# GLU projection groups moved from single-bank accumulation to the two-bank hi/cross GEMM path

A Trainium2 kernel in raw Bass, reviewed for correctness before it was run.

## The reference

~~~python
import math
import jax, jax.numpy as jnp
from jax import lax
import numpy as np
D_MODEL = 2048
BATCH = 1
SEQ = 256
DEPTH = 2
PLE_DIM = 256
D_A = D_MODEL // 2
A_GROUPS = 8
CONV_A_WIDTH = 31
D_B = D_MODEL // 2
RG_HEADS = 8
RG_HEAD_DIM = D_B // RG_HEADS
CONV_B_WIDTH = 4
RG_C = 8.0
SB_HEADS = 16
SB_HEAD_DIM = D_MODEL // SB_HEADS
BLOCK_Q = 128
D_FF = 4 * D_MODEL
N_EVEN = (DEPTH + 1) // 2
N_ODD = DEPTH // 2
EPS = 1e-6
D_IN_REC = 2 * D_A + 2 * D_B
kernel_name = "hybrid_conformer_rglru_stickbreaking_trunk"
def rms_norm(x, g):
    xf = x.astype(jnp.float32)
    y = xf * lax.rsqrt(jnp.mean(xf * xf, axis=-1, keepdims=True) + EPS)
    return (y * g.astype(jnp.float32)).astype(x.dtype)
def layer_norm(x, g, b):
    xf = x.astype(jnp.float32)
    mu = jnp.mean(xf, axis=-1, keepdims=True)
    var = jnp.mean(jnp.square(xf - mu), axis=-1, keepdims=True)
    y = (xf - mu) * lax.rsqrt(var + EPS)
    return (y * g.astype(jnp.float32) + b.astype(jnp.float32)).astype(x.dtype)
def causal_depthwise_conv(x, w, b):
    k_width = w.shape[0]
    out = lax.conv_general_dilated(
        x, w[:, None, :].astype(x.dtype), window_strides=(1,), padding=[(k_width - 1, 0)],
        dimension_numbers=("NWC", "WIO", "NWC"), feature_group_count=x.shape[-1])
    return out + b
def rg_lru(x, w_a, b_a, w_x, b_x, lam):
    bsz, seq, ch = x.shape
    xh = x.reshape(bsz, seq, RG_HEADS, RG_HEAD_DIM)
    r = jax.nn.sigmoid(jnp.einsum("bshi,hij->bshj", xh, w_a).reshape(bsz, seq, ch) + b_a)
    i = jax.nn.sigmoid(jnp.einsum("bshi,hij->bshj", xh, w_x).reshape(bsz, seq, ch) + b_x)
    log_a = -RG_C * r.astype(jnp.float32) * jax.nn.softplus(-lam.astype(jnp.float32))
    a = jnp.exp(log_a)
    mult = jnp.sqrt(-jnp.expm1(2.0 * log_a))
    u = mult * (i * x).astype(jnp.float32)
    def combine(c1, c2):
        a1, u1 = c1
        a2, u2 = c2
        return a1 * a2, a2 * u1 + u2
    _, h = lax.associative_scan(combine, (a, u), axis=1)
    return h.astype(x.dtype)
def conv_recurrent_mixer(hn, w_in, conv_a_w, conv_a_b, ln_a_g, ln_a_b,
                         conv_b_w, conv_b_b, w_rg_a, b_rg_a, w_rg_x, b_rg_x, rg_lambda, w_out):
    u = hn @ w_in
    a_val, a_gate, xr, gr = jnp.split(u, [D_A, 2 * D_A, 2 * D_A + D_B], axis=-1)
    ya = a_val * jax.nn.sigmoid(a_gate)
    ya = causal_depthwise_conv(ya, conv_a_w, conv_a_b)
    ya = jax.nn.silu(layer_norm(ya, ln_a_g, ln_a_b))
    xr = causal_depthwise_conv(xr, conv_b_w, conv_b_b)
    yb = rg_lru(xr, w_rg_a, b_rg_a, w_rg_x, b_rg_x, rg_lambda) * jax.nn.gelu(gr)
    return jnp.concatenate([ya, yb], axis=-1) @ w_out
def stick_breaking_attention(q, k, v):
    bsz, nh, seq, dh = q.shape
    n_blocks = seq // BLOCK_Q
    scale = 1.0 / math.sqrt(dh)
    q_blocks = q.reshape(bsz, nh, n_blocks, BLOCK_Q, dh).transpose(2, 0, 1, 3, 4)
    key_pos = jnp.arange(seq)
    def one_block(args):
        q_blk, blk_idx = args
        z = jnp.einsum("bhqd,bhkd->bhqk", q_blk, k,
                       preferred_element_type=jnp.float32) * scale
        q_pos = blk_idx * BLOCK_Q + jnp.arange(BLOCK_Q)
        mask = key_pos[None, :] < q_pos[:, None]
        log_one_minus = jnp.where(mask, -jax.nn.softplus(z), 0.0)
        key_axis = log_one_minus.ndim - 1
        tail = lax.cumsum(log_one_minus, axis=key_axis, reverse=True) - log_one_minus
        log_w = jax.nn.log_sigmoid(z) + tail
        w = jnp.where(mask, jnp.exp(log_w), 0.0)
        return jnp.einsum("bhqk,bhkd->bhqd", w.astype(v.dtype), v)
    out = lax.map(one_block, (q_blocks, jnp.arange(n_blocks)))
    return out.transpose(1, 2, 0, 3, 4).reshape(bsz, nh, seq, dh)
def stick_breaking_mixer(hn, w_qkv, w_o):
    bsz, seq, _ = hn.shape
    qkv = hn @ w_qkv
    q, k, v = jnp.split(qkv, 3, axis=-1)
    to_heads = lambda t: t.reshape(bsz, seq, SB_HEADS, SB_HEAD_DIM).transpose(0, 2, 1, 3)
    o = stick_breaking_attention(to_heads(q), to_heads(k), to_heads(v))
    o = o.transpose(0, 2, 1, 3).reshape(bsz, seq, D_MODEL)
    return o @ w_o
def squared_relu_mlp(hn, w_up, w_down):
    return jnp.square(jax.nn.relu(hn @ w_up)) @ w_down
def setup_inputs(seed: int = 0) -> dict:
    key = jax.random.key(seed)
    ks = jax.random.split(key, 32)
    f32 = jnp.float32
    nrm = lambda k, shape, fan_in: jax.random.normal(k, shape, f32) * (fan_in ** -0.5)
    gain = lambda k, shape: 1.0 + 0.05 * jax.random.normal(k, shape, f32)
    small = lambda k, shape: 0.02 * jax.random.normal(k, shape, f32)
    a_c = jax.random.uniform(ks[16], (N_EVEN, D_B), f32, 0.9, 0.999)
    a0 = a_c ** (1.0 / RG_C)
    rg_lambda = jnp.log(a0) - jnp.log1p(-a0)
    return {
        "x": jax.random.normal(ks[0], (BATCH, SEQ, D_MODEL), f32),
        "p": jax.random.normal(ks[1], (DEPTH, BATCH, SEQ, PLE_DIM), f32),
        "norm_mix_g": gain(ks[2], (DEPTH, D_MODEL)),
        "norm_mlp_g": gain(ks[3], (DEPTH, D_MODEL)),
        "norm_ple_g": gain(ks[4], (DEPTH, D_MODEL)),
        "norm_f_g": gain(ks[5], (D_MODEL,)),
        "w_in_rec": nrm(ks[6], (N_EVEN, D_MODEL, D_IN_REC), D_MODEL),
        "conv_a_w": nrm(ks[7], (N_EVEN, CONV_A_WIDTH, D_A), CONV_A_WIDTH),
        "conv_a_b": small(ks[8], (N_EVEN, D_A)),
        "ln_a_g": gain(ks[9], (N_EVEN, D_A)),
        "ln_a_b": small(ks[10], (N_EVEN, D_A)),
        "conv_b_w": nrm(ks[11], (N_EVEN, CONV_B_WIDTH, D_B), CONV_B_WIDTH),
        "conv_b_b": small(ks[12], (N_EVEN, D_B)),
        "w_rg_a": nrm(ks[13], (N_EVEN, RG_HEADS, RG_HEAD_DIM, RG_HEAD_DIM), RG_HEAD_DIM),
        "b_rg_a": small(ks[14], (N_EVEN, D_B)),
        "w_rg_x": nrm(ks[15], (N_EVEN, RG_HEADS, RG_HEAD_DIM, RG_HEAD_DIM), RG_HEAD_DIM),
        "b_rg_x": small(ks[17], (N_EVEN, D_B)),
        "rg_lambda": rg_lambda,
        "w_out_rec": nrm(ks[18], (N_EVEN, D_A + D_B, D_MODEL), D_A + D_B),
        "w_qkv": nrm(ks[19], (N_ODD, D_MODEL, 3 * D_MODEL), D_MODEL),
        "w_o_attn": nrm(ks[20], (N_ODD, D_MODEL, D_MODEL), D_MODEL),
        "w_mlp_up": nrm(ks[21], (DEPTH, D_MODEL, D_FF), D_MODEL),
        "w_mlp_down": nrm(ks[22], (DEPTH, D_FF, D_MODEL), D_FF),
        "w_ple_proj": nrm(ks[23], (DEPTH, PLE_DIM, D_MODEL), PLE_DIM),
        "w_ple_gate": nrm(ks[24], (DEPTH, D_MODEL, D_MODEL), D_MODEL),
    }
def reference(x, p, norm_mix_g, norm_mlp_g, norm_ple_g, norm_f_g, w_in_rec, conv_a_w, conv_a_b,
              ln_a_g, ln_a_b, conv_b_w, conv_b_b, w_rg_a, b_rg_a, w_rg_x, b_rg_x, rg_lambda,
              w_out_rec, w_qkv, w_o_attn, w_mlp_up, w_mlp_down, w_ple_proj, w_ple_gate):
    h = x
    for i in range(DEPTH):
        j = i // 2
        hn = rms_norm(h, norm_mix_g[i])
        if i % 2 == 0:
            mix = conv_recurrent_mixer(hn, w_in_rec[j], conv_a_w[j], conv_a_b[j], ln_a_g[j], ln_a_b[j],
                                       conv_b_w[j], conv_b_b[j], w_rg_a[j], b_rg_a[j], w_rg_x[j],
                                       b_rg_x[j], rg_lambda[j], w_out_rec[j])
        else:
            mix = stick_breaking_mixer(hn, w_qkv[j], w_o_attn[j])
        h = h + mix
        h = h + squared_relu_mlp(rms_norm(h, norm_mlp_g[i]), w_mlp_up[i], w_mlp_down[i])
        gate = jax.nn.sigmoid(rms_norm(h, norm_ple_g[i]) @ w_ple_gate[i])
        h = h + (p[i] @ w_ple_proj[i]) * gate
    return rms_norm(h, norm_f_g)
_drawn_inputs = setup_inputs
def setup_inputs(seed=0):
    import zlib
    import numpy as np
    out = dict(_drawn_inputs(seed))
    spreads = {}
    factors = {'norm_ple_g': 7.326, 'conv_a_b': 3.157, 'ln_a_b': 6.832, 'b_rg_a': 52.824, 'b_rg_x': 29.04}
    for name, (base, spread) in spreads.items():
        noise = np.random.default_rng([zlib.crc32(name.encode()), seed]).standard_normal(out[name].shape)
        drawn = base * np.exp(spread * noise) if base else spread * noise
        out[name] = __import__('jax').numpy.asarray(drawn.astype(out[name].dtype))
    for name, factor in factors.items():
        out[name] = (out[name] * factor).astype(out[name].dtype)
    return out
~~~

## The kernel before

This version passed the check below.

Parts that the change does not touch are left out, as marked.

~~~python
from contextlib import ExitStack
import concourse.bass as bass
from concourse import mybir
P = 128
D = 2048
T = 256
DA = D // 2
DB = D // 2
CA = 31
CB = 4
DH = 128
NT = D // P
NG = D // T
NRAW = 4
NSPL = 8
EPS = 1e-6
PAD_A = CA - 1
PAD_B = CB - 1
XRP = PAD_B + T + 1
ALU = mybir.AluOpType
ACT = mybir.ActivationFunctionType
F32 = mybir.dt.float32
F32R = mybir.dt.float32r
AX_X = mybir.AxisListType.X
G_REC, C_REC = 0, 2
C_RG = 16
G_GLU, C_GLU = 8, 34
G_OUTB, C_OUTB = 16, 66
G_PLE0, C_PLE0 = 24, 82
G_OUTA, C_OUTA = 32, 87
G_MLP0, C_MLP0 = 40, 103
G_GATE0, C_GATE0 = 104, 359
G_QKV, C_QKV = 112, 391
# ... lines 34 to 37 left out
CHUNKS = 812
H_MLP0, H_GATE0, H_OUT1, H_MLP1, H_GATE1 = 0, 8, 16, 24, 32
POOL_TAPS = (8, 8, 14, 12)
NPROD = 11
# ... lines 42 to 52 left out
LAM_STEPS = 17
OUT_PIECES = ((0, 2), (2, 6), (6, 11), (11, 16))
SUMMED = tuple(k for k in range(C_GLU + 17, C_OUTB, 2) if (k - C_GLU - 17) % 8 < 6)
WHOLE_GROUPS = 5
WHOLE = range(C_OUTB, C_OUTB + 2 * WHOLE_GROUPS)
# ... lines 58 to 63 left out
GAIN = 0
CONV_A_W = GAIN + 7 * NT
CONV_A_B = CONV_A_W + 8 * CA
LN_G = CONV_A_B + 8
LN_B = LN_G + 8
CONV_B_W = LN_B + 8
CONV_B_B = CONV_B_W + 8 * CB
RG_BA = CONV_B_B + 8
RG_BX = RG_BA + 8
LAMBDA = RG_BX + 8
NPAR = LAMBDA + 8
def trunk(nc, xT, pT, par, w_in, w_rg_a, w_rg_x, w_out, w_qkv, w_o, w_up, w_down, w_proj, w_gate, outT):
    with ExitStack() as ctx:
        def sb(name, shape, dt=F32):
            return ctx.enter_context(nc.sbuf_tensor(name, shape, dt))
        def sem(name):
            return ctx.enter_context(nc.semaphore(name))
# ... lines 81 to 98 left out
        XA = sb("XA", [P, NT, 2, T], F32R)
        with nc.sbuf_tensor("glu", [P, 8, PAD_A + T], F32) as glu, \
                nc.sbuf_tensor("xrp", [P, 2, XRP], F32) as xrp, \
                nc.sbuf_tensor("rest", [P, 8 * 2 * T - 8 * (PAD_A + T) - 2 * XRP], F32) as rest, \
                nc.sbuf_tensor("rg", [P, 8, 2, T], F32) as rg:
            pass
        XB = sb("XB", [P, NT, 2, T], F32R)
        with nc.sbuf_tensor("qk0", [P, 2, 2, 2, T], F32R) as qk0, nc.sbuf_tensor("v0", [P, 2, 2, T], F32R) as v0, \
                nc.sbuf_tensor("te", [P, 2, 384], F32) as te:
            pass
        pp = sb("pp", [P, NT, T])
        with nc.sbuf_tensor("wrg", [P, 2, 4, 2, 256], F32R) as wrg:
            pass
        with nc.sbuf_tensor("mlt", [P, 8, T], F32) as mlt, nc.sbuf_tensor("dec", [P, 8, T], F32) as dec:
            pass
        with nc.sbuf_tensor("y", [P, 8, T], F32) as y, nc.sbuf_tensor("y2", [P, T], F32) as y2, \
                nc.sbuf_tensor("prod", [P, NPROD, T], F32) as prod, nc.sbuf_tensor("onesA", [P, P], F32) as onesA:
            pass
        with nc.sbuf_tensor("acc", [P, 2, D], F32) as acc:
# ... lines 118 to 123 left out
        ps = ctx.enter_context(nc.psum_tensor("ps", [P, 4, 512], F32))
        Z = ctx.enter_context(nc.psum_tensor("Z", [P, 2, 512], F32))
        O = ctx.enter_context(nc.psum_tensor("O", [P, 2, 512], F32))
# ... lines 127 to 148 left out
        sum_ready = sem("sum_ready")
        res_ready = sem("res_ready")
        sq_ready = sem("sq_ready")
        res_hi = sem("res_hi")
        sq_folded = sem("sq_folded")
        res_tiles = sem("res_tiles")
        nacc_clear = sem("nacc_clear")
        stat_ready = sem("stat_ready")
        root_ready = sem("root_ready")
        rstd_ready = sem("rstd_ready")
        up_relu = sem("up_relu")
        up_sq = sem("up_sq")
        up_hi = sem("up_hi")
        up_tiles = sem("up_tiles")
        gate_scaled = sem("gate_scaled")
        gate_sig = sem("gate_sig")
        gate_mul = sem("gate_mul")
        glu_sig = sem("glu_sig")
        glu_ready = sem("glu_ready")
        conv_step = sem("conv_step")
        pool_step = sem("pool_step")
        prod_ready = sem("prod_ready")
        ln_sum = sem("ln_sum")
        conv_taken = sem("conv_taken")
        xr_step = sem("xr_step")
        xr_hi = sem("xr_hi")
        xr_tiles = sem("xr_tiles")
        gr_scaled = sem("gr_scaled")
        gr_ready = sem("gr_ready")
        rg_done = sem("rg_done")
        rg_act = sem("rg_act")
        rg_vec = sem("rg_vec")
        ln_part = sem("ln_part")
        ln_stat = sem("ln_stat")
        ln_act = sem("ln_act")
        ln_vec = sem("ln_vec")
        qk_scaled = sem("qk_scaled")
# ... lines 186 to 198 left out
        w_ready = sem("w_ready")
        w_hi = sem("w_hi")
        w_split = sem("w_split")
        o_ready = sem("o_ready")
        o_hi = sem("o_hi")
        att_tiles = sem("att_tiles")
        out_scaled = sem("out_scaled")
        out_ready = sem("out_ready")
        stored = sem("stored")
        ple_done = sem("ple_done")
        yb_tiles = sem("yb_tiles")
        ya_tiles = sem("ya_tiles")
        lam_abs = sem("lam_abs")
        lam_exp = sem("lam_exp")
        lam_chain = sem("lam_chain")
        def counts(base, turns):
            return base > 0 or not isinstance(turns, int)
        def crossed(g):
            return g - sum(n for first, n in ((G_MLP0, 32), (G_GATE0, 32), (G_OUT1, 8), (G_GATE1, 32)) if g >= first)
        def lo_there(engine, m, it):
            if m in WHOLE:
                engine.wait_ge(chunk_used, m + 1)
            elif m in SUMMED:
                engine.wait_ge(lo_summed[m % NSPL], 16 * sums(m) + 16)
            elif counts(m + 1, it):
                engine.wait_ge(lo_ready, it * 8 + cuts(m + 1))
        def bcast(ap, n):
            return ap.unsqueeze(1).broadcast_to([P, n, ap.shape[-1]])
        def par_col(c):
            return params[:, bass.ds(c, 1)]
        def gain(n, t):
            return par_col(t + (GAIN + n * NT))
        block = ctx.enter_context(nc.Block())
        @block.sync
        def _(sp):
            def load(m, it, src):
                lo_there(sp, m - NRAW, it)
                sp.dma_start(raw[:, m % NRAW, :, :], src).then_inc(raw_landed[m % NRAW], 16)
            def load_group(m, it, w, col, row0=0, rows=(0, 4, 8, 12)):
                for j, r in enumerate(rows):
                    src = w[bass.ds(row0 + r * P, 4 * P), bass.ds(col, 256)]
                    load(m + j, it, src.rearrange("(t p) n -> p t n", p=P))
# ... lines 241 to 383 left out
        def _(pe):
# ... lines 385 to 390 left out
            def lo_product(b, m, q, o, x, kt, stop, tokens_out):
                c, w = slice(o * P, (o + 1) * P), spl[:, m % NSPL, :, :, :]
                if tokens_out:
                    return pe.matmul(ps[:, b + o, 0:256], x[:, kt, 1, c], w[:, q, 0, :], start=False, stop=stop)
                return pe.matmul(ps[:, b + o, 0:256], w[:, q, 1, c], x[:, kt, 0, :], start=False, stop=stop)
            def chunk(b, m, it, x, kt0, first, last, tokens_out=False, releases=1):
                lo_there(pe, m, it)
                for q in range(4):
                    for o in range(2):
                        hi_product(b, m, q, o, x, kt0 + q, first and q == 0, tokens_out)
                    for o in range(2):
                        mm = lo_product(b, m, q, o, x, kt0 + q, last and q == 3, tokens_out)
                mm.then_inc(chunk_used, releases)
            def whole(g, gi, m, it, x, tiles=None, sums=None):
                b = 2 * (g % 2)
# ... lines 406 to 410 left out
                    if tiles is not None:
                        pe.wait_ge(*tiles[j])
                    pe.wait_ge(hi_ready, it * 8 + halved(m + j + 1))
                    for q in range(4):
                        for o in range(2):
                            hi_product(b, m + j, q, o, x, 4 * j + q, j == 0 and q == 0, False)
                for j in range(4):
                    lo_there(pe, m + j, it)
                    for q in range(4):
                        for o in range(2):
                            mm = lo_product(b, m + j, q, o, x, 4 * j + q, j == 3 and q == 3, False)
                    mm.then_inc(chunk_used, 1)
            def three(g, o, w, x, start, stop):
                out = ps[:, g % 4, o * 256:(o + 1) * 256]
                pe.matmul(out, w[0], x[0], start=start, stop=False, skip_group_check=True)
                pe.matmul(out, w[0], x[1], start=False, stop=False, skip_group_check=True)
                return pe.matmul(out, w[1], x[0], start=False, stop=stop, skip_group_check=True)
            def small_gemm(g, m, x, tiles, rows, mid=None):
                pe.wait_ge(sum_ready, g - 1 if g == G_GLU else g - 2 if g - G_GLU < 3 else g - 3)
                for j, row in enumerate(rows):
                    if mid is not None and j == len(rows) // 2:
                        mid()
                    if tiles is not None:
                        pe.wait_ge(*tiles[j])
                    lo_there(pe, m + j, 0)
                    for q in range(4):
                        for o in range(2):
                            w = [spl[:, (m + j) % NSPL, q, k, o * P:(o + 1) * P] for k in range(2)]
                            mm = three(g, o, w, [x[:, row + q, k, :] for k in range(2)], j == 0 and q == 0 and o == 0,
                                       j == len(rows) - 1 and q == 3)
                    mm.then_inc(chunk_used, 1)
            def whole_weights(g, m, x):
                pe.wait_ge(sum_ready, g - 3)
                pe.wait_ge(rg_vec, 12)
                for j in range(2):
                    pe.wait_ge(raw_landed[(m + j) % NRAW], 16 * ((m + j) // NRAW + 1))
                    for q in range(4):
                        for o in range(2):
                            mm = pe.matmul(ps[:, g % 4, o * 256:(o + 1) * 256], raw[:, (m + j) % NRAW, q, o * P:(o + 1) * P],
                                           x[:, 4 * j + q, :], start=(j == 0 and q == 0 and o == 0),
                                           stop=(j == 1 and q == 3), skip_group_check=True)
                    mm.then_inc(chunk_used, 1)
            def gemm(g, gi, m, it, x, tiles=None, rows=(0, 4, 8, 12), tokens_out=False, mid=None, releases=1, sums=None):
                if sums is not None:
                    pe.wait_ge(sum_ready, sums)
                elif counts(g - 1, gi):
                    pe.wait_ge(sum_ready, gi + (g - 1))
                for j, row in enumerate(rows):
                    if mid is not None and j == len(rows) // 2:
                        mid()
                    if tiles is not None:
                        pe.wait_ge(*tiles[j])
                    chunk(2 * (g % 2), m + j, it, x, row, j == 0, j == len(rows) - 1, tokens_out,
                          releases if j == len(rows) - 1 else 1)
            def first_pair(g, m, x, tiles, stat=None, releases=1, mid=None, sums=None, mid_at=2):
                for j in range(4):
# ... lines 467 to 488 left out
            def ple(g, m, layer, units):
                for u in units:
# ... lines 491 to 500 left out
                    else:
                        mm.then_inc(chunk_used, 5)
            def scores(pr, i, s):
                pe.wait_ge(qk_split, i * 6 + (3 * pr + 2))
# ... lines 505 to 537 left out
            def down(s, m, it, hid, tiles, mid=None):
                b = 2 * s
                for c in range(8):
# ... lines 541 to 546 left out
                    for q in range(2):
                        for t in range(2):
                            x = [hid[:, 2 * c + q, k, t * P:(t + 1) * P] for k in range(2)]
                            for n, (xh, wh) in enumerate(((0, 0), (1, 0), (0, 1))):
                                mm = pe.matmul(ps[:, b + t, :], x[xh], w[:, 2 * q:2 * q + 2, wh, :],
                                               start=(c == 0 and q == 0 and n == 0), stop=(c == 7 and q == 1 and n == 2))
                    mm.then_inc(chunk_used, 1)
            def turn(g, hidx, i):
                pe.wait_ge(sum_ready, g + 56 + 2 * i + 2)
# ... lines 556 to 643 left out
            for q in range(4):
# ... lines 645 to 649 left out
                for o in range(2):
                    mm = lo_product(0, 0, q, o, XA, q, False, False)
            mm.then_inc(chunk_used, 1)
            for m in range(1, 8):
                if m % 2 == 0:
                    pe.wait_ge(res_tiles, m + 2)
                chunk(2 * (m % 2), m, 0, XA, m // 2 * 4, m == 1, m >= 6)
            def rg_head(pair, j):
# ... lines 658 to 666 left out
                                       stop=(a == 1 and n == 2), skip_group_check=True)
                mm.then_inc(rg_done, 1)
            gemm(G_REC + 2, 0, 8, 0, XA, mid=lambda: stats(0))
            gemm(G_REC + 3, 0, 12, 0, XA, releases=3)
            gemm(G_REC + 4, 0, C_REC + 16, 0, XA)
            pe.wait_ge(lo_ready, C_RG + 2)
            rg_head(0, 0)
            rg_head(0, 1)
            gemm(G_REC + 5, 0, C_REC + 20, 0, XA)
            rg_head(1, 0)
            rg_head(1, 1)
            gemm(G_REC + 6, 0, C_REC + 24, 0, XA)
            rg_head(2, 0)
            rg_head(2, 1)
            gemm(G_REC + 7, 0, C_REC + 28, 0, XA)
            rg_head(3, 0)
            rg_head(3, 1)
            rows = (0, 4, 8, 12)
            small_gemm(G_GLU, C_GLU, XA, None, rows)
            small_gemm(G_GLU + 1, C_GLU + 4, XA, None, rows)
            for g in range(2, 8):
                small_gemm(G_GLU + g, C_GLU + 4 * g, XA, None, rows)
            def channel_sum(pair):
                pe.wait_ge(conv_taken, 2 * pair + 2)
                for t in (2 * pair, 2 * pair + 1):
                    mm = pe.matmul(O[:, 0, 0:256], onesA[:, :], y[:, t, :], start=(t == 0), stop=(t == 7),
                                   skip_group_check=True)
                if pair == 3:
                    mm.then_inc(ln_stat, 1)
            def ln_square():
                pe.wait_ge(ln_part, 1)
                pe.matmul(Z[:, 0, 0:256], onesA[:, :], nacc[:, :], start=True, stop=True).then_inc(ln_stat, 1)
            for s in range(WHOLE_GROUPS):
                if 2 <= s < 5:
                    channel_sum(s - 2)
                whole_weights(G_OUTB + s, C_OUTB + 2 * s, pp)
            for s in range(WHOLE_GROUPS, NG):
                if s == 5:
                    channel_sum(3)
                small_gemm(G_OUTB + s, C_OUTB + 2 * s, XB, [(yb_tiles, 1), (yb_tiles, 2)], (8, 12),
                           (lambda: ln_square()) if s == 6 else None)
            ple(G_PLE0, C_PLE0, 0, range(8))
            for s in range(NG):
                small_gemm(G_OUTA + s, C_OUTA + 2 * s, XB, [(ya_tiles, 1), (ya_tiles, 2)], (0, 4))
            mlp(G_MLP0, C_MLP0, XA, XB, 8, 1, 0, H_MLP0)
            after_mlp(G_GATE0, C_GATE0, XA, 16, 2, (G_MLP0, H_MLP0))
            def pair(s, i, first):
                g, m = G_QKV + 3 * s, C_QKV + 12 * s
                if first:
                    first_pair(g, m, XB, after_res(24), lambda: stats(3, columns=True))
                else:
                    gemm(g, i * 6, m, i * 3, XB)
                    gemm(g + 1, i * 6, m + 4, i * 3, XB, mid=lambda: suffix_sums(s - 1, i))
                gemm(g + 2, i * 6, m + 8, i * 3, XB, tokens_out=True,
                     mid=None if first else lambda: values(s - 1, i, (s - 1) % 2))
                scores(s, i, s)
# ... lines 723 to 734 left out
        def _(act):
            def copy(out, in_, scale=1.0):
                return act.activation(out, in_, ACT.Copy, scale=scale)
            def split(m, it=0):
                if m < CHUNKS:
                    act.wait_ge(raw_landed[m % NRAW], it * (16 * 8 // NRAW) + 16 * (m // NRAW + 1))
                    if counts(m - NSPL + 1, it):
                        act.wait_ge(chunk_used, it * 8 + (m - NSPL + 1))
                    copy(spl[:, m % NSPL, :, 0, :], raw[:, m % NRAW, :, :]).then_inc(hi_ready, 1)
            def period(m, it, k=4):
                for q in range(k):
                    split(m + NSPL + q, it)
            def split_rg(j):
                m = C_RG + j
                act.wait_ge(raw_landed[m % NRAW], 16 * (m // NRAW + 1))
                copy(wrg[:, j, :, 0, :], raw[:, m % NRAW, :, :]).then_inc(hi_ready, 1)
            def take_cross(g, gi, ready):
                if counts(g, gi):
                    act.wait_ge(sum_ready, gi + g)
                act.wait_ge(*ready)
                b = 2 * (g % 2)
                copy(cross[:, :, :], ps[:, b:b + 2, 256:512]).then_inc(cross_copied, 1)
            def group_done(m, it):
                return chunk_used, it * 8 + (m + 4)
# ... lines 759 to 775 left out
            def squares(t0):
                act.activation(tv[:, :, :], h[:, bass.ds(t0, 2), :], ACT.Square).then_inc(sq_ready, 1)
            def res_his(t0, n, X):
                for j in range(2):
# ... lines 780 to 793 left out
            def up(g, gi, m, it, u, t0, hid, norm_n=None, first=False):
# ... lines 795 to 797 left out
                act.wait_ge(up_relu, u + 1)
                act.activation(tv[:, :, :], tv[:, :, :], ACT.Square).then_inc(up_sq, 1)
                act.wait_ge(up_sq, u + 1)
                copy(hid[:, bass.ds(t0, 2), 0, :], tv[:, :, :]).then_inc(up_hi, 1)
            def gate(g, gi, m, it, k, hidx, t0, n, X, norm_n=None, first=False, steps={}):
                group(g, gi, m, it, first, 2, steps)
# ... lines 804 to 807 left out
                act.wait_ge(gate_scaled, k + 1)
                act.activation(tv[:, :, :], tv[:, :, :], ACT.Sigmoid).then_inc(gate_sig, 1)
                if not first:
                    split(m + 3 + NSPL, it)
# ... lines 812 to 856 left out
            def last_gate(g, n):
                act.wait_ge(sum_ready, g)
                for o in range(2):
                    if o == 0:
                        act.wait_ge(half_done, 1)
                        copy(cross[:, 0, :], ps[:, 2 * (g % 2), 256:512]).then_inc(half_cross, 1)
                    act.wait_ge(half_scaled, o + 1)
                    act.activation(tv[:, o, :], tv[:, o, :], ACT.Sigmoid).then_inc(half_sig, 1)
                    if o == 1:
                        act.activation(lamc[:, 0:1], epsb[:, :], ACT.Sqrt)
# ... lines 867 to 869 left out
                    if o == 0:
                        act.activation(tv[:, 0, :], h[:, 14, :], ACT.Square).then_inc(half_sq, 1)
                    act.wait_ge(half_sq, o + 1)
                    act.activation(h[:, 14 + o, :], h[:, 14 + o, :], ACT.Identity,
# ... lines 874 to 903 left out
            def gelu_gate(c):
                act.wait_ge(gr_scaled, c + 1)
                act.activation(pp[:, bass.ds(c * 2 + 8, 2), :], tv[:, :, :], ACT.Gelu_apprx_tanh).then_inc(gr_ready, 1)
            def head_sigmoids(pair):
                act.wait_ge(rg_done, pair * 2 + 2)
# ... lines 909 to 913 left out
            def rec_pair(c):
# ... lines 915 to 936 left out
                else:
                    for q in range(4):
                        split(m + q)
                    take_cross(G_REC + 2 * c, 0, group_done(C_REC + 8 * c, 0))
                    for q in range(4, 6):
                        split(m + q)
                    head_sigmoids(0)
                    round_x(c)
                    for q in range(6, 8):
                        split(m + q)
                    take_cross(G_REC + 2 * c + 1, 0, group_done(C_REC + 8 * c + 4, 0))
                    gelu_gate(c)
            def rg_sqrt(half):
                act.activation(small[:, 3, 0:1], epsb[:, :], ACT.Sqrt)
                act.wait_ge(rg_vec, (2, 9)[half])
                v = mlt[:, 4 * half:4 * half + 4, :]
                act.activation(v, v, ACT.Sqrt).then_inc(rg_act, 1)
            def rg_exp(half):
                act.wait_ge(lam_chain, LAM_STEPS)
                act.wait_ge(rg_act, (2, 7)[half])
                for t in range(4 * half, 4 * half + 4):
                    r = act.activation(dec[:, t, :], rg[:, t, 0, :], ACT.Exp, scale=nlamc[:, t:t + 1])
                r.then_inc(rg_act, 1)
            def rg_tanh(half):
                for t in range(4 * half, 4 * half + 4):
                    r = act.activation(mlt[:, t, :], rg[:, t, 0, :], ACT.Tanh, scale=lamc[:, t:t + 1])
                r.then_inc(rg_act, 1)
            def glu_gate(c):
                act.wait_ge(sum_ready, G_GLU + 2 * c + 2)
                act.activation(tv[:, :, :], tv[:, :, :], ACT.Sigmoid).then_inc(glu_sig, 1)
            for m in range(8, 11):
                split(m)
            take_cross(G_REC, 0, (chunk_used, 7))
            for m in range(11, 14):
                split(m)
            take_cross(G_REC + 1, 0, (chunk_used, 8))
            for m in range(14, 16):
                split(m)
            norm(0)
            split_rg(0)
            split_rg(1)
            split(18)
            take_cross(G_REC + 2, 0, (chunk_used, 12))
            split(19)
            round_x(0)
            gelu_gate(0)
            for m in range(20, 24):
                split(m)
            round_x(1)
            split(24)
            take_cross(G_REC + 3, 0, (chunk_used, 16))
            split(25)
            gelu_gate(1)
            rec_pair(2)
            rec_pair(3)
            split(C_GLU + NSPL)
            rg_sqrt(1)
            split(C_GLU + NSPL + 1)
            split(C_GLU + NSPL + 2)
            split(C_GLU + NSPL + 3)
            split(C_GLU + NSPL + 4)
            split(C_GLU + NSPL + 5)
            glu_gate(0)
            split(C_GLU + NSPL + 6)
            split(C_GLU + NSPL + 7)
            def products(pair, a, b):
                act.wait_ge(glu_ready, pair + 1)
                for n in range(a, b):
                    j, g = CA - POOL_TAPS[pair] + n // 2, products_upto(pair) + n
                    t = 2 * pair + n % 2
                    if g >= NPROD:
                        act.wait_ge(pool_step, added_before(g - NPROD))
                    copy(prod[:, g % NPROD, :], glu[:, t, j:j + T], par_col(t * CA + (CONV_A_W + j))).then_inc(prod_ready, 1)
            def glu_pair(c):
                n = 2 * POOL_TAPS[c - 1]
                for q in range(8):
                    if c < 3:
                        split(C_GLU + NSPL + 8 * c + q)
                    if 1 <= q < 7:
                        products(c - 1, (q - 1) * n // 6, q * n // 6)
                    if c == 3 and q == 1:
                        act.wait_ge(rg_vec, 12)
                        copy(XB[:, 8:16, 0, :], pp[:, 0:8, :]).then_inc(rg_act, 1)
                glu_gate(c)
            act.wait_ge(rg_vec, 11)
            glu_pair(1)
            for c in range(2, 4):
                glu_pair(c)
            def ple_out(g, m, layer, units):
                for u in units:
                    if u == 0:
                        act.wait_ge(sum_ready, g)
                    act.wait_ge(*((ple_done, 7 * layer + u + 1) if u < 7 else (chunk_used, m + 5)))
                    copy(pp[:, 2 * u:2 * u + 2, :], ps[:, (g + u) % 4, :]).then_inc(sum_ready, 1)
            def ln_silu(k):
                act.wait_ge(ln_vec, 3 + k)
                for t in range(4 * k, 4 * k + 4):
# ... lines 1034 to 1089 left out
            def qkv(part, s, i, first=False):
# ... lines 1091 to 1107 left out
                out = vv[s][:, :, 0, :] if part == 2 else qk[s][:, part, :, 0, :]
                copy(out, tv[:, :, :]).then_inc(qk_hi, 1)
            for s in range(2):
                for part in range(3):
# ... lines 1112 to 1133 left out
        def _(dve):
# ... lines 1135 to 1159 left out
            def lo_of(X, t0, n, v):
                return dve.tensor_tensor(X[:, bass.ds(t0, n), 1, :], v, X[:, bass.ds(t0, n), 0, :].bitcast(F32),
                                         ALU.subtract)
            def take_sum(g, gi, out=None, ci=None):
                b = 2 * (g % 2)
                dve.wait_ge(cross_copied, (gi if ci is None else ci) + (crossed(g) + 1))
                dve.tensor_tensor(tv[:, :, :] if out is None else out, cross[:, :, :], ps[:, b:b + 2, 0:256],
                                  ALU.add).then_inc(sum_ready, 1)
            def scaled(g, gi, out, done):
                dve.wait_ge(sum_ready, gi + (g + 1))
                dve.tensor_tensor(out, tv[:, :, :], bcast(rB[:, :], 2), ALU.mult).then_inc(done, 1)
            def norm(n, columns=False):
                dve.wait_ge(root_ready, n + 1)
# ... lines 1173 to 1182 left out
            def fold(f):
                dve.wait_ge(sq_ready, f + 1)
                dve.tensor_tensor(tv[:, 0, :], tv[:, 0, :], tv[:, 1, :], ALU.add).then_inc(sq_folded, 1)
                dve.wait_ge(sq_folded, f * 2 + 1)
                dve.tensor_tensor(nacc[:, :], nacc[:, :], tv[:, 0, :], ALU.add).then_inc(sq_folded, 1)
                dve.wait_ge(sq_folded, f * 2 + 2)
            def res_los(f, t0, n, X):
# ... lines 1190 to 1195 left out
            def add_h(hidx, t0):
                ht = h[:, bass.ds(t0, 2), :]
                dve.tensor_tensor(ht, ht, tv[:, :, :], ALU.add).then_inc(res_ready, 1)
                dve.wait_ge(res_ready, hidx + 1)
            def residual(f, t0, n, X):
# ... lines 1201 to 1203 left out
            def up(g, gi, ci, m, it, u, t0, hid, norm_n=None, first=False):
# ... lines 1205 to 1210 left out
                dve.wait_ge(up_hi, u + 1)
                lo_of(hid, t0, 2, tv[:, :, :]).then_inc(up_tiles, 1)
                dve.wait_ge(up_tiles, u + 1)
            def proj(g, gi, m, it, hidx, t0, first=False, later=0, steps={}):
# ... lines 1215 to 1217 left out
            def collect(s, m, it, col, before, fresh):
                dve.wait_ge(chunk_used, it * 8 + (m + 8))
                if not fresh:
                    dve.wait_ge(sum_ready, before)
# ... lines 1222 to 1241 left out
            def gate(g, gi, m, it, k, f, hidx, t0, n, X, norm_n=None, first=False, steps={}):
# ... lines 1243 to 1249 left out
                dve.wait_ge(gate_sig, k + 1)
                dve.tensor_tensor(tv[:, :, :], tv[:, :, :], pp[:, bass.ds(t0, 2), :], ALU.mult).then_inc(gate_mul, 1)
                dve.wait_ge(gate_mul, k + 1)
                add_h(hidx, t0)
# ... lines 1254 to 1300 left out
            def last_gate(g, f):
                for o in range(2):
                    v, t, b = tv[:, o, :], 14 + o, 2 * (g % 2) + o
                    if o == 0:
                        dve.wait_ge(half_cross, 1)
                        dve.tensor_tensor(v, cross[:, 0, :], ps[:, b, 0:256], ALU.add).then_inc(half_step, 1)
                        dve.wait_ge(half_step, 1)
                        dve.tensor_tensor(v, v, rB[:, :], ALU.mult).then_inc(half_scaled, 1)
                    else:
                        dve.wait_ge(half_done, 2)
                        dve.tensor_tensor(v, ps[:, b, 0:256], rB[:, :], ALU.mult).then_inc(half_scaled, 1)
                    dve.wait_ge(half_sig, o + 1)
                    dve.tensor_tensor(v, v, pp[:, t, :], ALU.mult).then_inc(half_step, 1)
# ... lines 1314 to 1409 left out
            norm(0)
            dve.tensor_tensor(xr, xr, bcast(rB[:, :], 2), ALU.mult).then_inc(xr_step, 1)
            short_conv(0)
            dve.wait_ge(sum_ready, 2)
            dve.tensor_tensor(tv[:, :, :], tv[:, :, :], bcast(rB[:, :], 2), ALU.mult).then_inc(gr_scaled, 1)
            split_rg(0)
            split_rg(1)
# ... lines 1417 to 1420 left out
            dve.wait_ge(sum_ready, 3)
            dve.tensor_tensor(xr, xr, bcast(rB[:, :], 2), ALU.mult).then_inc(xr_step, 1)
            x_rest(0)
            short_conv(1)
# ... lines 1425 to 1466 left out
                dve.wait_ge(rg_vec, (3, 9)[half])
                v = i_[:, part(half), :]
                dve.tensor_tensor(v, v, mlt[:, part(half), :], ALU.mult).then_inc(rg_vec, 1)
            def rg_scan(half):
                dve.wait_ge(rg_vec, (4, 10)[half])
                for t in range(4 * half, 4 * half + 4):
                    r = dve.tensor_tensor_scan(rg[:, t, 0, :], dec[:, t, :], rg[:, t, 1, :], 0.0, ALU.mult, ALU.add)
                r.then_inc(rg_vec, 1)
            def rg_out(half):
                dve.wait_ge(rg_vec, (5, 11)[half])
                dve.tensor_tensor(pp[:, part(half), :], r_[:, part(half), :],
                                  pp[:, 4 * half + 8:4 * half + 12, :], ALU.mult).then_inc(rg_vec, 1)
            rec_pair(3)
            split(C_REC + NSPL + 28)
            rg_input(0)
            split(C_REC + NSPL + 29)
            rg_drive(0)
            rg_scan(0)
            def take_scaled(g, m, out):
                dve.wait_ge(chunk_used, m + 4)
                dve.tensor_tensor(out, ps[:, g % 4, :].rearrange("p (o n) -> p o n", o=2), bcast(rB[:, :], 2),
                                  ALU.mult).then_inc(sum_ready, 1)
                dve.wait_ge(sum_ready, g + 1)
            def glu_value(c):
                take_scaled(G_GLU + 2 * c, C_GLU + 8 * c, glu[:, 2 * c:2 * c + 2, PAD_A:])
            def glu_gate(c, meanwhile=None):
                take_scaled(G_GLU + 2 * c + 1, C_GLU + 8 * c + 4, tv[:, :, :])
                if meanwhile is not None:
                    meanwhile()
                dve.wait_ge(glu_sig, c + 1)
                gl = glu[:, bass.ds(c * 2, 2), PAD_A:]
                dve.tensor_tensor(gl, gl, tv[:, :, :], ALU.mult).then_inc(glu_ready, 1)
                dve.wait_ge(glu_ready, c + 1)
            dve.wait_ge(gr_ready, 4)
            rg_input(1)
            split(C_REC + NSPL + 30)
            rg_out(0)
            glu_value(0)
            rg_decay(1)
            rg_root(1)
            split(C_REC + NSPL + 31)
            split(C_GLU + NSPL)
            rg_drive(1)
            rg_scan(1)
            split(C_GLU + NSPL + 1)
            split(C_GLU + NSPL + 2)
            rg_out(1)
            split(C_GLU + NSPL + 3)
            split(C_GLU + NSPL + 4)
            glu_gate(0, lambda: split(C_GLU + NSPL + 5))
            split(C_GLU + NSPL + 6)
            split(C_GLU + NSPL + 7)
            def conv(pair, a, b):
                p, base = pair % 2 * T, steps_upto(pair)
                if a == 0:
                    dve.wait_ge(glu_ready, pair + 1)
                for n in range(a, b):
                    t, j, o = 2 * pair + n % 2, n // 2, Z[:, n % 2, p:p + T]
                    x, w = glu[:, t, j:j + T], par_col(t * CA + (CONV_A_W + j))
                    if j == 0:
                        r = dve.tensor_scalar(o, x, w, par_col(t + CONV_A_B), ALU.mult, ALU.add)
# ... lines 1528 to 1563 left out
            def add_small(g, m, t0):
                dve.wait_ge(chunk_used, m + 2)
                ht = h[:, bass.ds(t0, 2), :]
                dve.tensor_tensor(ht, ht, ps[:, g % 4, :].rearrange("p (o n) -> p o n", o=2), ALU.add).then_inc(sum_ready, 1)
            def tree(out):
                dve.tensor_tensor(dec[:, 0:4, :], dec[:, 0:4, :], dec[:, 4:8, :], ALU.add).then_inc(ln_sum, 1)
# ... lines 1570 to 1589 left out
            dve.wait_ge(ln_stat, 1)
            dve.tensor_tensor(y[:, :, :], y[:, :, :], bcast(O[:, 0, 0:256], 8), ALU.subtract).then_inc(ln_vec, 1)
            add_outb(4)
            split(m + 2)
# ... lines 1594 to 1601 left out
            for k in range(2):
                yk = y[:, 4 * k:4 * k + 4, :]
                dve.tensor_tensor(yk, yk, bcast(nacc[:, :], 4), ALU.mult).then_inc(ln_vec, 1)
            for q in range(5, 7):
                split(m + q)
# ... lines 1607 to 1657 left out
            def qkv(part, s, i, first=False):
# ... lines 1659 to 1674 left out
                if part == 0:
                    dve.scalar_tensor_tensor(out=tv[:, :, :], in0=tv[:, :, :], scalar=float(DH) ** -0.5,
                                             in1=bcast(rB[:, :], 2), op0=ALU.mult, op1=ALU.mult).then_inc(qk_scaled, 1)
                elif part == 1:
                    dve.tensor_tensor(tv[:, :, :], tv[:, :, :], bcast(rB[:, :], 2), ALU.mult).then_inc(qk_scaled, 1)
                else:
                    for t in range(2):
# ... lines 1682 to 1684 left out
                X = vv[s] if part == 2 else qk[s][:, part, :, :, :]
                lo_of(X, 0, 2, tv[:, :, :]).then_inc(qk_split, 1)
                dve.wait_ge(qk_split, i * 6 + (3 * s + part + 1))
            for s in range(2):
# ... lines 1689 to 1710 left out
            for q, (t0, t1) in enumerate(OUT_PIECES):
                dve.wait_ge(out_scaled, (1, 3, 6, 9)[q])
                hq = h[:, t0:t1, :]
                dve.tensor_tensor(hq, hq, bcast(O[:, 0, 0:256], t1 - t0), ALU.mult).then_inc(out_ready, 1)
def _columns(a, n):
    import numpy as np
    return np.asarray(a).reshape(-1, n, P).transpose(2, 0, 1).reshape(P, -1)
def kernel(x, p, norm_mix_g, norm_mlp_g, norm_ple_g, norm_f_g, w_in_rec, conv_a_w, conv_a_b, ln_a_g, ln_a_b,
# ... lines 1719 to 1735 left out
    aps = {k: nc.dram_tensor(f"in_{k}", v.shape, mybir.dt.from_np(v.dtype), kind="ExternalInput").ap()
           for k, v in ins.items()}
    out = nc.dram_tensor("outT", (D, T), F32, kind="ExternalOutput").ap()
# ... lines 1739 to 1742 left out
~~~

## The change

The eight GLU groups (`G_GLU` to `G_GLU + 7`) now use the general `gemm`, which keeps the main and cross products in separate column halves of a bank pair, instead of three accumulating products per bank in `small_gemm`. ScalarE copies the cross half out with `take_cross`. VectorE adds it to the main half into `O[:, 1, :]` with `take_sum`, then scales by `rB` into `glu` or `tv`. New semaphores `glu_scaled` and `glu_gated` order the scaling, and `crossed` and the bank-reuse waits are renumbered to match.

~~~diff
--- before.py
+++ after.py
@@ -163,8 +163,10 @@
         gate_scaled = sem("gate_scaled")
         gate_sig = sem("gate_sig")
         gate_mul = sem("gate_mul")
         glu_sig = sem("glu_sig")
+        glu_scaled = sem("glu_scaled")
+        glu_gated = sem("glu_gated")
         glu_ready = sem("glu_ready")
         conv_step = sem("conv_step")
         pool_step = sem("pool_step")
         prod_ready = sem("prod_ready")
@@ -213,9 +215,9 @@
         lam_chain = sem("lam_chain")
         def counts(base, turns):
             return base > 0 or not isinstance(turns, int)
         def crossed(g):
-            return g - sum(n for first, n in ((G_MLP0, 32), (G_GATE0, 32), (G_OUT1, 8), (G_GATE1, 32)) if g >= first)
+            return g - sum(n for first, n in ((G_MLP0, 24), (G_GATE0, 32), (G_OUT1, 8), (G_GATE1, 32)) if g >= first)
         def lo_there(engine, m, it):
             if m in WHOLE:
                 engine.wait_ge(chunk_used, m + 1)
             elif m in SUMMED:
@@ -425,9 +427,9 @@
                 pe.matmul(out, w[0], x[0], start=start, stop=False, skip_group_check=True)
                 pe.matmul(out, w[0], x[1], start=False, stop=False, skip_group_check=True)
                 return pe.matmul(out, w[1], x[0], start=False, stop=stop, skip_group_check=True)
             def small_gemm(g, m, x, tiles, rows, mid=None):
-                pe.wait_ge(sum_ready, g - 1 if g == G_GLU else g - 2 if g - G_GLU < 3 else g - 3)
+                pe.wait_ge(sum_ready, g - 3)
                 for j, row in enumerate(rows):
                     if mid is not None and j == len(rows) // 2:
                         mid()
                     if tiles is not None:
@@ -439,9 +441,9 @@
                             mm = three(g, o, w, [x[:, row + q, k, :] for k in range(2)], j == 0 and q == 0 and o == 0,
                                        j == len(rows) - 1 and q == 3)
                     mm.then_inc(chunk_used, 1)
             def whole_weights(g, m, x):
-                pe.wait_ge(sum_ready, g - 3)
+                pe.wait_ge(sum_ready, g - 1 if g == G_OUTB else g - 2 if g - G_OUTB < 3 else g - 3)
                 pe.wait_ge(rg_vec, 12)
                 for j in range(2):
                     pe.wait_ge(raw_landed[(m + j) % NRAW], 16 * ((m + j) // NRAW + 1))
                     for q in range(4):
@@ -681,12 +683,10 @@
             gemm(G_REC + 7, 0, C_REC + 28, 0, XA)
             rg_head(3, 0)
             rg_head(3, 1)
             rows = (0, 4, 8, 12)
-            small_gemm(G_GLU, C_GLU, XA, None, rows)
-            small_gemm(G_GLU + 1, C_GLU + 4, XA, None, rows)
-            for g in range(2, 8):
-                small_gemm(G_GLU + g, C_GLU + 4 * g, XA, None, rows)
+            for g in range(8):
+                gemm(G_GLU + g, 0, C_GLU + 4 * g, 0, XA)
             def channel_sum(pair):
                 pe.wait_ge(conv_taken, 2 * pair + 2)
                 for t in (2 * pair, 2 * pair + 1):
                     mm = pe.matmul(O[:, 0, 0:256], onesA[:, :], y[:, t, :], start=(t == 0), stop=(t == 7),
@@ -961,9 +961,10 @@
                 for t in range(4 * half, 4 * half + 4):
                     r = act.activation(mlt[:, t, :], rg[:, t, 0, :], ACT.Tanh, scale=lamc[:, t:t + 1])
                 r.then_inc(rg_act, 1)
             def glu_gate(c):
-                act.wait_ge(sum_ready, G_GLU + 2 * c + 2)
+                take_cross(G_GLU + 2 * c + 1, 0, (chunk_used, C_GLU + 8 * c + 8))
+                act.wait_ge(glu_gated, c + 1)
                 act.activation(tv[:, :, :], tv[:, :, :], ACT.Sigmoid).then_inc(glu_sig, 1)
             for m in range(8, 11):
                 split(m)
             take_cross(G_REC, 0, (chunk_used, 7))
@@ -993,13 +994,14 @@
             rg_sqrt(1)
             split(C_GLU + NSPL + 1)
             split(C_GLU + NSPL + 2)
             split(C_GLU + NSPL + 3)
+            take_cross(G_GLU, 0, (chunk_used, C_GLU + 4))
             split(C_GLU + NSPL + 4)
             split(C_GLU + NSPL + 5)
-            glu_gate(0)
             split(C_GLU + NSPL + 6)
             split(C_GLU + NSPL + 7)
+            glu_gate(0)
             def products(pair, a, b):
                 act.wait_ge(glu_ready, pair + 1)
                 for n in range(a, b):
                     j, g = CA - POOL_TAPS[pair] + n // 2, products_upto(pair) + n
@@ -1011,8 +1013,10 @@
                 n = 2 * POOL_TAPS[c - 1]
                 for q in range(8):
                     if c < 3:
                         split(C_GLU + NSPL + 8 * c + q)
+                    if q == 4:
+                        take_cross(G_GLU + 2 * c, 0, (chunk_used, C_GLU + 8 * c + 4))
                     if 1 <= q < 7:
                         products(c - 1, (q - 1) * n // 6, q * n // 6)
                     if c == 3 and q == 1:
                         act.wait_ge(rg_vec, 12)
@@ -1481,19 +1485,20 @@
             rg_input(0)
             split(C_REC + NSPL + 29)
             rg_drive(0)
             rg_scan(0)
-            def take_scaled(g, m, out):
-                dve.wait_ge(chunk_used, m + 4)
-                dve.tensor_tensor(out, ps[:, g % 4, :].rearrange("p (o n) -> p o n", o=2), bcast(rB[:, :], 2),
-                                  ALU.mult).then_inc(sum_ready, 1)
+            def take_scaled(g, out):
+                total = O[:, 1, :].rearrange("p (o n) -> p o n", o=2)
+                take_sum(g, 0, total)
                 dve.wait_ge(sum_ready, g + 1)
+                return dve.tensor_tensor(out, total, bcast(rB[:, :], 2), ALU.mult)
             def glu_value(c):
-                take_scaled(G_GLU + 2 * c, C_GLU + 8 * c, glu[:, 2 * c:2 * c + 2, PAD_A:])
+                take_scaled(G_GLU + 2 * c, glu[:, 2 * c:2 * c + 2, PAD_A:]).then_inc(glu_scaled, 1)
             def glu_gate(c, meanwhile=None):
-                take_scaled(G_GLU + 2 * c + 1, C_GLU + 8 * c + 4, tv[:, :, :])
+                take_scaled(G_GLU + 2 * c + 1, tv[:, :, :]).then_inc(glu_gated, 1)
                 if meanwhile is not None:
                     meanwhile()
+                dve.wait_ge(glu_scaled, c + 1)
                 dve.wait_ge(glu_sig, c + 1)
                 gl = glu[:, bass.ds(c * 2, 2), PAD_A:]
                 dve.tensor_tensor(gl, gl, tv[:, :, :], ALU.mult).then_inc(glu_ready, 1)
                 dve.wait_ge(glu_ready, c + 1)
~~~

## The check

The check is the build for the chip, then a run in the instruction-level simulator with its race detector on. The run must end, and the outputs must be finite and agree with the reference within bounds. The ways it can end:

A. it passes
B. a data race: two accesses to the same memory (SBUF, PSUM or DRAM) that nothing orders, a PSUM bank conflict among them
C. a semaphore race: a wait that different increments can meet, or an increment or clear that is not ordered with a wait and can change what the wait sees
D. deadlock or hang: instructions wait on each other for ever, whether the build finds the cycle, the simulator stops, or the run times out
E. NaN or inf turns up in an output or on the way
F. wrong values: finite, but they differ from the reference by more than the check allows
G. a read of memory that was never written or still holds another tile's data, or an access out of bounds
H. the build refuses the kernel: no space, an operand or instruction that the hardware rules do not allow, or a check of the builder such as low-precision accumulation
I. the chip stops the program with an error

## The review, before the run

**Group numbering.** Groups 0–15 are now crossed and groups 16–39 are not. `(G_MLP0, 24)` gives `crossed(40) = 16`, and for group 8 it gives 8. The first GLU sum therefore waits for `cross_copied >= 9`. The eight recurrent groups supply exactly 8, so the ninth must come from `take_cross(G_GLU, ...)`. The numbering is consistent.

**PSUM bank reuse.**
- `gemm(8)` takes banks 0 and 1 after `sum_ready >= 7`, when group 6 has been summed.
- `gemm(9)` takes banks 2 and 3 after `sum_ready >= 8`.
- `whole_weights` for group 16 (bank 0) waits for 15, which covers group 14.
- Group 17 (bank 1) waits for 15, group 18 (bank 2) for 16, and group 19 (bank 3) for 16, which covers group 15.
- From group 20 on, `g - 3` is the old four-bank rule. These are safe.

**Operands.** `take_sum` has one SBUF input (`cross`), one PSUM input and a 4-byte PSUM output. The scale reads `O` from PSUM and `rB`. No instruction has two PSUM tensor inputs, and the shapes agree as `[P, 2, 256]`.

**`O[:, 1, :]`.**
- The read after write is ordered by `dve.wait_ge(sum_ready, g + 1)`.
- The visible `channel_sum` uses only bank 0 of `O`.
- For pair 0, the value scale and the next sum into `O` have `rg_scan(1)` between them. That waits on a later VectorE increment, so the reuse is ordered.
- For later pairs this depends on the conv steps between, which are elided.

**`tv` and `glu`.** `glu_gated` orders scale before sigmoid, and `glu_sig` orders sigmoid before product. `glu_scaled` covers the value half. Each counts once per pair, and the waits are `c + 1`.

**Engine order around the first GLU pair.** This place deserves the least trust, because VectorE's value step did not depend on ScalarE's `cross` copy before.

VectorE's program order is `rg_out(0)`, `glu_value(0)`, `rg_decay(1)`, `rg_root(1)`, and later `rg_drive(1)`. `glu_value(0)` calls `take_sum(8, 0, total)`, which now starts with `dve.wait_ge(cross_copied, ...)` at 9.

ScalarE's program order is `rec_pair(3)`, `split(42)`, `rg_sqrt(1)`, `split(43)` to `split(45)`, `take_cross(G_GLU, 0, ...)`. `rg_sqrt(1)` contains `act.wait_ge(rg_vec, (2, 9)[half])`, so it waits for 9.

The visible waits fix the `rg_vec` count:
- In half 0, sqrt needs 2 (decay and root), drive needs 3 (input), scan needs 4 and out needs 5.
- After that come `rg_input(1)` = 6 and `rg_out(0)` = 7.
- `rg_decay(1)` = 8 and `rg_root(1)` = 9.
- Drive(1) makes 10, scan(1) 11 and out(1) 12. These match the waits 10, 11 and 12 elsewhere.

The bodies of decay and root are elided, but the totals leave no other assignment. By its purpose, too, the second square root reads the `mlt` half that `rg_root(1)` prepares.

When VectorE reaches `glu_value(0)`, `rg_vec` is 7. VectorE waits for the ninth `cross_copied`, which ScalarE issues only after `rg_sqrt(1)`. ScalarE waits there for `rg_vec = 9`, which VectorE issues only after `glu_value(0)`. Neither engine can pass.

Nothing else in the listing closes the gap. The engine streams are in order, and `take_cross` is the only visible path by which group 8's copy signals. TensorE can finish group 8, but it then stalls in group 9 on the low half of chunk 41, whose VectorE split also lies behind `glu_value(0)`.

Ahead of its read, the old `take_scaled` waited only on `chunk_used`, so this order was harmless before. Issuing group 8's `take_cross` before `rg_sqrt(1)` would remove the cycle.

**Numerics.** The same three products are summed, so no tolerance trouble is expected. No earlier race is visible, because the stall comes before VectorE's first write of `O[:, 1, :]`.

Chances: A 3%, B 2%, C 1%, D 92%, E 0%, F 1%, G 0%, H 1%, I 0%.

Forecast: D

## The result

The version deadlocked.

~~~text
DeadlockException: Deadlock detected!
simulate(): machine quiescent with 44 timeline(s) still parked — deadlock:
  core 0 I-10583: parked on SemWait { wait: SyncWait { sync_type: semaphore, id: 169, ant_name: Some("rg_vec"), wait_mode: sem_ge_imm, wait_value: Some(9), wait_reg: None }, receive_overhead_ns: 8 }
  core 0 I-10585: parked on DeviceAcquire { device: Engine { engine: Activation, component: WAIT_STAGE }, role: OTHER, parts: DeviceParts { mask: 65535, mode: 0 } }
  core 0 I-13598: parked on SemWait { wait: SyncWait { sync_type: semaphore, id: 135, ant_name: Some("cross_copied"), wait_mode: sem_ge_imm, wait_value: Some(9), wait_reg: None }, receive_overhead_ns: 7 }
  core 0 I-13600: parked on DeviceAcquire { device: Engine { engine: DVE, component: WAIT_STAGE }, role: OTHER, parts: DeviceParts { mask: 65535, mode: 0 } }
  core 0 I-13602: parked on DeviceAcquire { device: Engine { engine: DVE, component: WAIT_STAGE }, role: OTHER, parts: DeviceParts { mask: 65535, mode: 0 } }
  core 0 I-13604: parked on DeviceAcquire { device: Engine { engine: DVE, component: WAIT_STAGE }, role: OTHER, parts: DeviceParts { mask: 65535, mode: 0 } }
  core 0 I-13606: parked on DeviceAcquire { device: Engine { engine: DVE, component: WAIT_STAGE }, role: OTHER, parts: DeviceParts { mask: 65535, mode: 0 } }
  core 0 I-13608: parked on DeviceAcquire { device: Engine { engine: DVE, component: WAIT_STAGE }, role: OTHER, parts: DeviceParts { mask: 65535, mode: 0 } }
  core 0 I-13610: parked on DeviceAcquire { device: Engine { engine: DVE, component: WAIT_STAGE }, role: OTHER, parts: DeviceParts { mask: 65535, mode: 0 } }
  core 0 I-1598: parked on SemWait { wait: SyncWait { sync_type: semaphore, id: 104, ant_name: Some("hi_ready"), wait_mode: sem_ge_imm, wait_value: Some(52), wait_reg: None }, receive_overhead_ns: 8 }
  core 0 I-186: parked on SemWait { wait: SyncWait { sync_type: semaphore, id: 105, ant_name: Some("lo_ready"), wait_mode: sem_ge_imm, wait_value: Some(42), wait_reg: None }, receive_overhead_ns: 0 }
  core 0 I-2573: parked on DeviceAcquire { device: Engine { engine: PE, component: WAIT_STAGE }, role: OTHER, parts: DeviceParts { mask: 65535, mode: 0 } }
  core 0 I-2573: parked on SemWait { wait: SyncWait { sync_type: semaphore, id: 105, ant_name: Some("lo_ready"), wait_mode: sem_ge_imm, wait_value: Some(42), wait_reg: None }, receive_overhead_ns: 29 }
  core 0 I-2574: parked on DeviceAcquire { device: Engine { engine: PE, component: WAIT_STAGE }, role: OTHER, parts: DeviceParts { mask: 65535, mode: 0 } }
[cut]
~~~

## The repair

A later version passed the same check. Against the failing version:

~~~diff
--- before.py
+++ after.py
@@ -985,23 +985,23 @@
                 split(m)
             round_x(1)
             split(24)
             take_cross(G_REC + 3, 0, (chunk_used, 16))
             split(25)
             gelu_gate(1)
             rec_pair(2)
             rec_pair(3)
             split(C_GLU + NSPL)
+            take_cross(G_GLU, 0, (chunk_used, C_GLU + 4))
             rg_sqrt(1)
             split(C_GLU + NSPL + 1)
             split(C_GLU + NSPL + 2)
             split(C_GLU + NSPL + 3)
-            take_cross(G_GLU, 0, (chunk_used, C_GLU + 4))
             split(C_GLU + NSPL + 4)
             split(C_GLU + NSPL + 5)
             split(C_GLU + NSPL + 6)
             split(C_GLU + NSPL + 7)
             glu_gate(0)
             def products(pair, a, b):
                 act.wait_ge(glu_ready, pair + 1)
                 for n in range(a, b):
                     j, g = CA - POOL_TAPS[pair] + n // 2, products_upto(pair) + n
~~~

## Which parts matter

Each of these was run through the same check:

- only the part of the repair at lines 994 to 994 (from `rg_sqrt(1)`) of the failing version: failed with a data race ("PsumBankConflict: PSUM bank conflict (core 0): Activation READ(ps) and the earlier PE WRITE(ps) both use PSUM bank 0, partitions 0-31, and nothing orders them: the earlier instruction is PE instruction #690 and engine Activation is only synchronized with PE instructions through #625. Two engines may not access one 2048-byte PSUM bank within the same 32-partition quadrant at the same time, reads included and whether or not their bytes overlap (here partitions 0-127 on PE and 0-127 on Activation): the bank is one single-ported RAM per partition and the har")
- only the part of the repair at lines 998 to 998 (from `take_cross(G_GLU, 0, (chunk_used, C_GLU + 4))`) of the failing version: deadlocked, as before

## Why

**The two waits.** The change gave VectorE's value step a dependency on ScalarE that it did not have before. Before the change, the wait in `take_scaled` ahead of its read was on `chunk_used` alone, which TensorE increments. Now it calls `take_sum`, which starts with `dve.wait_ge(cross_copied, (gi if ci is None else ci) + (crossed(g) + 1))`. For group 8 (`G_GLU`), `crossed(8)` subtracts nothing, so the wait is for 9. The eight recurrent groups supply 8 copies, and the ninth must come from `take_cross(G_GLU, 0, (chunk_used, C_GLU + 4))`.

**ScalarE in code order.** After `rec_pair(3)` come `split(C_GLU + NSPL)`, `rg_sqrt(1)`, three more splits, and only then that `take_cross`. Inside `rg_sqrt(1)` stands `act.wait_ge(rg_vec, (2, 9)[half])`, a wait for 9.

**VectorE in code order.** `rg_input(1)`, a split, `rg_out(0)`, `glu_value(0)`, `rg_decay(1)`, `rg_root(1)`. Counting the visible waits upward, `rg_vec` stands at 7 when `glu_value(0)` is reached. Steps 8 and 9 belong to `rg_decay(1)` and `rg_root(1)`, behind it.

So ScalarE waits for a step that lies behind VectorE's wait, and VectorE waits for a copy that lies behind ScalarE's wait. The tool shows both: `rg_vec` with `wait_value: Some(9)` beside an entry parked on `engine: Activation`, and `cross_copied` with `wait_value: Some(9)` beside a row parked on `engine: DVE`.

**What follows from the cycle.** TensorE is parked on `lo_ready` 42. VectorE's split of chunk 40, `split(C_REC + NSPL + 30)`, lies before `glu_value(0)`. Its split of chunk 41, `split(C_REC + NSPL + 31)`, lies after. The other entries printed fit engines starved by these two; the list is cut.

**The repair.** It moves the group 8 `take_cross` ahead of `rg_sqrt(1)`. There the copy needs only `sum_ready >= 8` and `chunk_used >= 38`. Group 8's chunks are 34 to 37, whose low halves VectorE splits before `glu_value(0)`, so neither count lies behind the cycle. VectorE then gets its ninth copy, runs on to `rg_root(1)`, and frees ScalarE. This is a cure: the circular dependency is gone, and no wait was weakened.

**Which part does what.**
- Deleting the late call alone deadlocked as before. The ninth copy would then have to come from `glu_gate(0)`, which is also behind `rg_sqrt(1)` and itself needs group 8's sum.
- Adding the early call alone got past this deadlock but left two copies of group 8. The late one waits only for `sum_ready >= 8` and `chunk_used >= 38`, while group 10 may write bank 0 again once `sum_ready` is 9. The check reported an Activation read of bank 0 not ordered after a PE write, with Activation synchronized only through #625 and the write at #690. A group makes 64 product calls in `chunk`. If each is one numbered instruction, #625 ends group 8 and #690 opens group 10, which fits.

Both parts are therefore needed: the insertion breaks the cycle, and the deletion keeps one copy per group.

**What is not to blame.** The repair leaves `crossed`, the changed bank waits, `glu_scaled`, `glu_gated` and the use of `O[:, 1, :]` as they were, and that version passed.

**Not settled.** The bodies of `rg_decay` and `rg_root` are left out, so which of them makes each step to 9 is inferred from the counts. The race message names no source line.

## On a chip

It would hang a chip too: ScalarE and VectorE each run their own instruction stream in order, and these two semaphore waits can never be met. This rests on the code, and on the Trainium skill's page "Debugging Trainium Hangs", which lists an unsatisfiable set of semaphore waits as a cause of kernel hangs; no chip run is shown.

## The review in hindsight

The review was right, in both the letter and the cause. The deciding step was to write both engines' program order side by side with counts: "When VectorE reaches `glu_value(0)`, `rg_vec` is 7. VectorE waits for the ninth `cross_copied`, which ScalarE issues only after `rg_sqrt(1)`." The tool shows the two waits parked at the values that the review derived, 9 and 9.

The statement that TensorE would stall in group 9 on chunk 41's low half agrees with the `lo_ready` 42 entry. The remedy named, issuing group 8's `take_cross` before `rg_sqrt(1)`, is the repair that passed.

The review left the reuse of `O[:, 1, :]` for later pairs open because the conv steps are left out. The passing version keeps that code unchanged.

## What to carry to other kernels

When a change makes one engine wait on another that it did not wait on before, list both in-order streams around the new wait with the semaphore counts at each point. Then check that the awaited increment does not sit behind a wait that the waiter itself must satisfy later. When moving a signalling step earlier, move it and do not duplicate it: here the extra copy read a PSUM bank that another engine was already free to rewrite.
